# A change to a kernel

A Trainium2 kernel in raw Bass. Each change is traced through the code before it is run; then its result is given, and at the end why.

## The inputs

From the reference program:

~~~python
D_MODEL = 2048
BATCH = 1
SEQ = 256
DEPTH = 1
CHUNK = 64
N_MEM = 256
MIX_WIDTH = D_MODEL
W_A = MIX_WIDTH // 2
G_A = 8
GA_DIM = W_A // G_A
SGU_BLOCK = 128
W_B = MIX_WIDTH - W_A
H_B = 8
DH_B = W_B // H_B
Q_BLOCK = 128
X_HEADS = 4
X_DH = D_MODEL // X_HEADS
D_FF = 5632
EPS = 1e-6
kernel_name = "hybrid_sgu_stickbreak_macaron_block"
_drawn_inputs = setup_inputs
def setup_inputs(seed: int = 0) -> dict:
    key = jax.random.key(seed)
    ks = jax.random.split(key, 32)
    f32 = jnp.float32
    def w(k, shape, fan_in):
        return jax.random.normal(k, shape, f32) * (fan_in ** -0.5)
    def gain(k, shape):
        return 1.0 + 0.05 * jax.random.normal(k, shape, f32)
    L = DEPTH
    return {
        "x": jax.random.normal(ks[0], (BATCH, SEQ, D_MODEL), f32),
        "mem": jax.random.normal(ks[1], (BATCH, N_MEM, D_MODEL), f32),
        "ffn1_norm": gain(ks[2], (L, D_MODEL)),
        "ffn1_w_in": w(ks[3], (L, D_MODEL, 2 * D_FF), D_MODEL),
        "ffn1_w_out": w(ks[4], (L, D_FF, D_MODEL), D_FF),
        "mix_norm": gain(ks[5], (L, D_MODEL)),
        "w_mix_in": w(ks[6], (L, D_MODEL, 2 * W_A + 3 * W_B), D_MODEL),
        "ln_v_gain": gain(ks[7], (L, W_A)),
        "ln_v_bias": 0.02 * jax.random.normal(ks[8], (L, W_A), f32),
        "spatial_w": w(ks[9], (L, G_A, SGU_BLOCK, SGU_BLOCK), SGU_BLOCK),
        "spatial_b": 1.0 + 0.1 * jax.random.normal(ks[10], (L, G_A, SGU_BLOCK), f32),
        "gnorm_a": gain(ks[11], (L, W_A)),
        "gnorm_b": gain(ks[12], (L, W_B)),
        "w_mix_out": w(ks[13], (L, MIX_WIDTH, D_MODEL), MIX_WIDTH),
        "cross_norm": gain(ks[14], (L, D_MODEL)),
        "mem_norm": gain(ks[15], (L, D_MODEL)),
        "w_cq": w(ks[16], (L, D_MODEL, D_MODEL), D_MODEL),
        "w_ckv": w(ks[17], (L, D_MODEL, 2 * D_MODEL), D_MODEL),
        "w_co": w(ks[18], (L, D_MODEL, D_MODEL), D_MODEL),
        "ffn2_norm": gain(ks[19], (L, D_MODEL)),
        "ffn2_w_in": w(ks[20], (L, D_MODEL, 2 * D_FF), D_MODEL),
        "ffn2_w_out": w(ks[21], (L, D_FF, D_MODEL), D_FF),
        "final_norm": gain(ks[22], (D_MODEL,)),
    }
def setup_inputs(seed=0):
    import zlib
    import numpy as np
    out = dict(_drawn_inputs(seed))
    spreads = {}
    factors = {'ln_v_gain': 3.582,
     'ln_v_bias': 8.0,
     'cross_norm': 8.0,
     'mem_norm': 8.0,
     'ffn2_norm': 4.025}
    for name, (base, spread) in spreads.items():
        noise = np.random.default_rng([zlib.crc32(name.encode()), seed]).standard_normal(out[name].shape)
        drawn = base * np.exp(spread * noise) if base else spread * noise
        out[name] = __import__('jax').numpy.asarray(drawn.astype(out[name].dtype))
    for name, factor in factors.items():
        out[name] = (out[name] * factor).astype(out[name].dtype)
    return out
~~~

## The kernel

This version passes the check below. Parts that the changes do not touch are left out, as marked.

~~~python
from contextlib import ExitStack
import concourse.bass as bass
from concourse import mybir
from concourse.alu_op_type import AluOpType as ALU
P = 128
D = 2048
TOK = 256
FF = 5632
W_GROUP = 1024
HEADS_B = 8
EPS = 1e-6
CH = 512
NT = TOK // P
UK = 2
RING = 4
DC = D // CH
KT = D // P
# ... lines 18 to 25 stand in the diff
CKV = MIX_IN + 10 * U8
MIX_OUT = CKV + 2 * DC * U8
CQ = MIX_OUT + DC * U8
CO = CQ + DC * U8
FFN2_IN = CO + DC * U8
FFN2_OUT = FFN2_IN + 2 * FJ * U8
UNITS = FFN2_OUT + DC * U22
# ... lines 33 to 39 stand in the diff
         ("h3", DC), ("hid2", FJ)]
AUX = ["sgu0", "sgu1"]
# ... lines 42 to 49 left out
GAIN_AT = {}
# ... lines 51 to 55 left out
VALUES = [("bv", 2), ("cv", DC)]
def number(order, name, k=0):
    n = 0
    for other, count in order:
        if other == name:
            return n + k
        n += count
    raise KeyError(name)
def split_number(name, k=0):
# ... lines 65 to 78 stand in the diff
    if u >= RING or not after_long:
# ... lines 80 to 88 left out
def encoder_block(nc, x, x_cols, mem, mem_cols, gain_cols, ws_cols, ffn1_w_in, ffn1_w_out, w_mix_in,
# ... lines 90 to 94 left out
    AX = mybir.AxisListType.X
    ctx = ExitStack()
    with ctx:
        def sb(name, shape, dt=f32, scope=ctx):
            return scope.enter_context(nc.sbuf_tensor(name, shape, dt))
        def sem(name):
            return ctx.enter_context(nc.semaphore(name))
        def stat(name):
            return STATS.index(name)
        ident = sb("ident", [P, P])
        tri = sb("tri", [P, P])
        ones = sb("ones", [P, P])
        later = sb("later", [P, P])
# ... lines 108 to 114 stand in the diff
        mv = sb("mv", [P, 8, 2])
# ... lines 116 to 122 stand in the diff
        b_hi = sb("b_hi", [P, KT, TOK], f32r)
        b_lo = sb("b_lo", [P, KT, TOK], f32r)
        raw = sb("raw", [P, RING, UK, CH])
        w_hi = sb("w_hi", [P, RING, UK, CH], f32r)
        w_lo = sb("w_lo", [P, RING, UK, CH], f32r)
        stage = sb("stage", [P, NT, CH])
        memq = sb("memq", [P, NT, CH])
        row_gain = sb("row_gain", [P, 2, W_GROUP])
        junk = sb("junk", [P, CH])
# ... lines 132 to 134 left out
            x_t = sb("x_t", [P, KT, TOK], f32, region)
# ... lines 136 to 140 left out
        with ExitStack() as region:
            qk_t = sb("qk_t", [P, 2 * HEADS_B, TOK], f32, region)
            uv = sb("uv", [P, NT, 2 * W_GROUP], f32, region)
            with ExitStack() as inner:
# ... lines 145 to 148 left out
                sp_lo = sb("sp_lo", [P, 2, 384], f32r, inner)
                with ExitStack() as early:
                    ws_t = sb("ws_t", [P, 8, P], f32, early)
# ... lines 152 to 164 stand in the diff
        aux = ctx.enter_context(nc.psum_tensor("aux", [P, 2, CH], f32))
        aux4 = aux[:].rearrange("p a (b n) -> p (a b) n", b=2)
        w_loaded = [sem(f"w_loaded{r}") for r in range(RING)]
        w_hi_done = sem("w_hi_done")
        w_lo_done = sem("w_lo_done")
        w_used = sem("w_used")
# ... lines 171 to 173 left out
        turned = sem("turned")
        t_hi = sem("t_hi")
        t_read = sem("t_read")
        aux_full = sem("aux_full")
        aux_read = sem("aux_read")
# ... lines 179 to 185 stand in the diff
        mem_t_in = [sem(f"mem_t_in{q}") for q in range(DC)]
# ... lines 187 to 189 left out
        ln_in = sem("ln_in")
# ... lines 191 to 196 stand in the diff
        staged = sem("staged")
        gelu_done = sem("gelu_done")
        val_done = sem("val_done")
# ... lines 200 to 202 left out
        stat_in = sem("stat_in")
        stat_out = sem("stat_out")
# ... lines 205 to 218 left out
        yb_done = sem("yb_done")
# ... lines 220 to 229 stand in the diff
        act_self = sem("act_self")
# ... lines 231 to 236 left out
        def _(eng):
# ... lines 238 to 247 stand in the diff
                              ).then_inc(w_loaded[u % RING], 16)
            def send(turn, src, ready, count):
                eng.wait_ge(ready, count)
                eng.dma_start(bounce[bass.ds(turn, 1)].rearrange("a (t p) n -> p (a t) n", p=P), src
                              ).then_inc(sent, 16)
            def fetch(turn, first=False):
                eng.wait_ge(sent, 16 * turn + 16)
# ... lines 255 to 354 left out
            ffn_out(ffn2_w_out, FFN2_OUT, "hid2", FFN2_IN, None)
            def store(t, cols):
                eng.dma_start(out[0, t * P:(t + 1) * P, cols], h[:, t, cols]).then_inc(out_stored, 16)
# ... lines 358 to 367 stand in the diff
            def chain(ins):
# ... lines 369 to 382 stand in the diff
                eng.wait_ge(stat_in, k + 1)
                eng.tensor_tensor(rstd[:, k, 0:n], tot[:, k, 0:n], minus_half[:, 0:n], ALU.pow
                                  ).then_inc(stat_out, 1)
            def affine(half):
                cols = slice(half * CH, (half + 1) * CH)
                v = uv[:, :, W_GROUP + half * CH:W_GROUP + (half + 1) * CH]
                eng.wait_ge(v_norm, half + 1)
# ... lines 390 to 435 left out
                last.then_inc(ex_masked, 1)
# ... lines 437 to 444 stand in the diff
            def chain(ins):
                steps[0] += 1
                ins.then_inc(act_self, 1)
                eng.wait_ge(act_self, steps[0])
            def split(base, n, u, length=U8, after_long=False, wait=True):
                loads = slot_loads(base, u % RING) + u // RING + rate(u, length) * n
                eng.wait_ge(w_loaded[u % RING], 16 * loads + 16)
# ... lines 452 to 454 left out
            def fill_hi(ready, count, dst, gain=None):
                eng.wait_ge(ready, count)
                if gain is None:
                    eng.activation(dst, tp[:], ACT.Copy).then_inc(t_hi, 1)
                    return
                for i in range(4):
                    last = eng.activation(dst[:, i], tp[:, i], ACT.Copy,
                                          scale=gains[:, bass.ds(gain + i, 1)])
                last.then_inc(t_hi, 1)
# ... lines 464 to 470 left out
            def mem_part_hi(q):
                eng.wait_ge(mem_t_in[q], 16)
                for k in range(4 * q, 4 * q + 4):
                    last = eng.activation(b_hi[:, k], mem_t[:, k], ACT.Copy,
                                          scale=gains[:, GAIN_AT["mem_norm"] + k:
                                                      GAIN_AT["mem_norm"] + k + 1])
                last.then_inc(mem_hi, 1)
            def squares(name, n, src):
# ... lines 479 to 488 stand in the diff
                squares(name, n, h[:, :, bass.ds(CH * n, CH)])
            def to_stage(first, acc_at, rs, free, count):
                eng.wait_ge(w_used, first + U8)
                eng.wait_ge(free, count)
# ... lines 493 to 523 left out
            def ffn_out(base, hid, name, h_hi, gain):
# ... lines 525 to 528 left out
                with eng.Fori(1, DC) as n:
                    for u in range(U22):
# ... lines 531 to 534 left out
                        if u == U8 + 1 and h_hi is not None:
                            fill_hi(turned, number(TURNS, name) + n,
# ... lines 537 to 543 stand in the diff
                eng.wait_ge(gains_in, 16)
                for p in range(2 * U8):
# ... lines 546 to 552 stand in the diff
                        eng.wait_ge(w_loaded[0], 16)
                        eng.activation(w_hi[:, 0, 1], raw[:, 0, 1], ACT.Copy).then_inc(w_hi_done, 1)
# ... lines 555 to 560 stand in the diff
                        eng.wait_ge(x_in[q], 16)
                        squares("x", q, h[:, :, q * CH:(q + 1) * CH])
# ... lines 563 to 565 left out
            def gelu(c, done):
                eng.wait_ge(w_used, done)
# ... lines 568 to 571 left out
            for c in range(10):
                first = MIX_IN + U8 * c
                for u in range(U8):
                    split(MIX_IN, c, u, after_long=c == 0)
                    if u == 0 and c == 2:
                        eng.wait_ge(stat_out, stat("h1") + 1)
# ... lines 578 to 580 left out
                    if u == 1 and 5 <= c <= 6:
                        eng.wait_ge(ya_done, c - 4)
# ... lines 583 to 591 stand in the diff
                                             else number(TURNS, "h1", 3) + 1))
# ... lines 593 to 642 left out
            def exponentials(head):
                eng.wait_ge(nmax_done, head + 1)
                for t in range(NT):
# ... lines 646 to 657 stand in the diff
                        exponentials(c - 2)
                    if u == 3 and c >= 1:
                        if c == 1:
# ... lines 661 to 668 stand in the diff
                        fill_hi(t_full, number(PE_FILLS, "h2") + 1, b_hi[:, 3 * 4:4 * 4],
                                GAIN_AT["cross_norm"] + 3 * 4)
            def turned_h3_hi(k):
                fill_hi(turned, number(TURNS, "h3", k) + 1, b_hi[:, 4 * k:4 * k + 4],
# ... lines 673 to 678 stand in the diff
                    to_stage(CQ + U8 * 3, 1, "h2", sent, 16 * number(TURNS, "cq2") + 16)
# ... lines 680 to 694 left out
            def first_pair_of_h3(silu):
# ... lines 696 to 702 left out
                        turned_h3_hi(DC - 1)
# ... lines 704 to 730 stand in the diff
            def chain(ins):
                steps[0] += 1
                ins.then_inc(dve_self, 1)
                eng.wait_ge(dve_self, steps[0])
            def split(u, count):
                eng.wait_ge(w_hi_done, count + 1)
                eng.tensor_tensor(w_lo[:, u % RING], raw[:, u % RING], w_hi[:, u % RING].bitcast(f32),
                                  ALU.subtract).then_inc(w_lo_done, 1)
            def fill_lo(split_fill, dst, hi, gain=None):
                eng.wait_ge(t_hi, split_fill + 1)
                if gain is None:
                    eng.tensor_tensor(dst, tp[:], hi.bitcast(f32), ALU.subtract).then_inc(t_read, 1)
                    return
                for i in range(4):
                    last = eng.scalar_tensor_tensor(
                        out=dst[:, i], in0=tp[:, i], scalar=gains[:, bass.ds(gain + i, 1)],
                        in1=hi[:, i].bitcast(f32), op0=ALU.mult, op1=ALU.subtract)
                last.then_inc(t_read, 1)
# ... lines 749 to 764 left out
            def turn(k, dst):
                eng.wait_ge(fetched, 64 * k + 64)
                eng.transpose(dst.rearrange("p k (b j) -> p b k j", j=32),
                              xs.rearrange("p b (k i) -> p b k i", i=32)).then_inc(turned, 1)
            def turn_fill(name, n, k):
                eng.wait_ge(t_read, number(FILLS, name) + n)
                turn(k, tp[:])
# ... lines 772 to 860 left out
            def first_pair_of_x():
                for p in range(2 * U8):
                    if p == 0:
                        for k, ready in ((0, first_hi), (1, t_hi)):
                            eng.wait_ge(ready, 1)
                            eng.scalar_tensor_tensor(
                                out=a_lo[:, k], in0=x_t[:, k], scalar=gains[:, k:k + 1],
                                in1=a_hi[:, k].bitcast(f32), op0=ALU.mult, op1=ALU.subtract
                                ).then_inc((first_lo, t_read)[k], 1)
                            eng.wait_ge((first_hi, w_hi_done)[k], 2 - k)
                            eng.tensor_tensor(w_lo[:, 0, k], raw[:, 0, k], w_hi[:, 0, k].bitcast(f32),
                                              ALU.subtract).then_inc((first_lo, w_lo_done)[k], 1)
# ... lines 873 to 878 stand in the diff
            hidden = ffn_in(FFN1_IN, "x", first_pair_of_x, "hid1", b_hi, b_lo)
            ffn_out(FFN1_OUT, hidden, "hid1", "h1", a_hi, a_lo, GAIN_AT["mix_norm"])
            def normalise_v(half):
                v = uv[:, :, W_GROUP + half * CH:W_GROUP + (half + 1) * CH]
                k = stat(f"ln{half}")
                eng.wait_ge(gelu_done, half + 1)
# ... lines 885 to 916 left out
            for c in range(10):
                first = MIX_IN + U8 * c
                for u in range(U8):
# ... lines 920 to 924 left out
                    if u == 1 and c == 7:
                        eng.wait_ge(stat_out, stat("ya") + 1)
                        for t in range(NT):
# ... lines 928 to 934 stand in the diff
                    if u == 3 and c == 0:
# ... lines 936 to 1040 left out
            def row_maxima(head):
                eng.wait_ge(aux_full, AUX.index(f"s{head}") + 1)
                chain(eng.tensor_reduce(out=nmax[:], in_=aux4[:, 0:NT], axis=AX, op=ALU.max))
                eng.tensor_scalar(nmax[:], nmax[:], -float(CH) ** -0.5, None, ALU.mult).then_inc(nmax_done, 1)
            def normalise(head):
                eng.wait_ge(prob_exp, head + 1)
                chain(eng.reciprocal(esum[:], esum[:]))
                for t in range(NT):
                    last = eng.tensor_scalar(prob[:, t], prob[:, t], esum[:, t:t + 1], None, ALU.mult)
# ... lines 1050 to 1065 stand in the diff
                    split(u, first + u)
                    if u == 0 and c == 0:
                        turn_fill("h2", DC - 2, number(TURNS, "h2", DC - 2))
                    if u == 1 and c == 0:
# ... lines 1070 to 1081 stand in the diff
                        residual(first, 1, DC - 1)
# ... lines 1083 to 1086 left out
            def turned_h3(c, u):
# ... lines 1088 to 1090 left out
                if (c, u) in H3_AT:
                    k = H3_AT.index((c, u))
                    fill_lo(split_number("h3", k), b_lo[:, 4 * k:4 * k + 4],
# ... lines 1094 to 1099 stand in the diff
                    row_maxima(2 + u // U8)
# ... lines 1101 to 1107 stand in the diff
                for u in range(U8):
# ... lines 1109 to 1131 left out
            ffn_out(FFN2_OUT, hidden, "hid2", "out", None, None, None)
            def last_residual(t, cols):
# ... lines 1134 to 1165 stand in the diff
                eng.wait_ge(w_lo_done, unit + 1)
                for i in range(UK):
                    x_hi, x_lo = k_of(i)
                    for t in range(NT):
                        dst = acc[:, bass.ds(NT * acc_at + t, 1), :]
                        rows = slice(t * P, (t + 1) * P)
# ... lines 1172 to 1231 left out
            def fill_h(name, res, n):
# ... lines 1233 to 1241 stand in the diff
                    for k in tiles:
                        for t in range(NT):
                            last = eng.matmul(acc[:, NT * side + t], x[:, k, t * P:(t + 1) * P],
                                              w[:, p % RING, k - UK * u], start=start and k == 0, stop=False)
                    return last
                eng.wait_ge(*x_hi_in)
                eng.wait_ge(*w_hi_in)
                part(a_hi, w_hi, start=True)
                eng.wait_ge(*x_lo_in)
                part(a_lo, w_hi)
                eng.wait_ge(*w_lo_in)
                return part(a_hi, w_lo)
            def first_pair_of_x():
                by_part(0, [0], (first_hi, 1), (first_hi, 2), (first_lo, 1), (first_lo, 2))
# ... lines 1256 to 1261 stand in the diff
                        continue
                    eng.wait_ge(t_read, number(FILLS, "x", u) + 1)
# ... lines 1264 to 1345 left out
            for c in range(DC):
                first = MIX_OUT + U8 * c
                if c < 2:
                    eng.wait_ge(staged, number(STAGED, "ck", 2 + c) + 1)
                else:
                    eng.wait_ge(res_done, number(RESIDUAL, "h2", c - 2) + 1)
                for u in range(U8):
                    if c == 0 and u % 2 == 0:
# ... lines 1354 to 1365 stand in the diff
                for m in range(NT):
                    for t in range(NT):
                        last = eng.transpose(aux4[:, 2 + m, t * P:(t + 1) * P],
# ... lines 1369 to 1380 stand in the diff
                if c < 2:
                    eng.wait_ge(res_done, number(RESIDUAL, "h2", 2 + c) + 1)
                else:
                    eng.wait_ge(staged, number(STAGED, "cq", c - 2) + 1)
                for u in range(U8):
                    if c == 0 and u % 2 == 0:
                        eng.wait_ge(t_read, number(FILLS, "h2", u // 2) + 1)
                    unit_d(first, u, b_hi, b_lo, c % 2)
                    if u == 2 and c == 0:
                        fill_h("h2", "h2", DC - 1)
                    if u == 1 and c >= 2:
# ... lines 1392 to 1398 stand in the diff
                if (c, u) == (1, 0):
                    eng.wait_ge(staged, number(STAGED, "cq", 3) + 1)
                if u % 2 == 0 and c == 0:
                    eng.wait_ge(aux_read, AUX.index(f"o{u // 2}") + 1)
                products(CO + pos, pos % RING,
                         lambda i: (a_hi[:, UK * u + i], a_lo[:, UK * u + i]), c, u == 0, u == U8 - 1)
                if pos % U8 == 1:
# ... lines 1406 to 1412 stand in the diff
                for u in range(U8):
                    unit_d(CO + U8 * c, u, a_hi, a_lo, c % 2)
# ... lines 1415 to 1420 left out
    turned = np.arange(CH).reshape(4, 4, 32).transpose(1, 0, 2).reshape(-1)
# ... lines 1422 to 1433 left out
        for col in cols_of[name] if name in cols_of else ():
# ... lines 1435 to 1438 left out
    def chunks(cols, length=U8):
# ... lines 1440 to 1446 left out
        "mem": inputs["mem"], "mem_cols": k_tiles(inputs["mem"][0].T),
# ... lines 1448 to 1476 left out
~~~

## The check

Each version is built for the chip and then run in the instruction-level simulator with its race detector on. The run must end, and the outputs must be finite and agree with the reference within bounds. A version can fail by a data race, a semaphore race, a deadlock, NaN or inf, wrong values, a read of memory that it has not written, or a refusal by the build. The simulator fills memory that was never written with NaN and refuses most reads of bytes that still belong to an earlier tile.

## Change 1, to the kernel above

~~~diff
--- before.py
+++ after.py
@@ -18,8 +18,9 @@
 U8 = KT // UK
 FKT = FF // P
 U22 = FKT // UK
-WARM = 8
+WARM = 9
 FJ = FF // CH
+OUT_SCALE = float(D) ** -0.5
 FFN1_IN = 0
 FFN1_OUT = FFN1_IN + 2 * FJ * U8
 MIX_IN = FFN1_OUT + DC * U22
@@ -33,7 +34,7 @@
 MIX_COLS = [1024, 1536, 0, 512, 2048, 3072, 2560, 3584, 4096, 4608]
 CKV_COLS = [D + CH * c for c in range(DC)] + [CH * c for c in range(DC)]
 FILLS = [("x", U8), ("hid1", FJ), ("h1", DC), ("ya0", 1), ("ya1", 1), ("yb0", 1), ("yb1", 1),
-         ("h2", DC), ("h3", DC), ("hid2", FJ)]
+         ("h2", DC)] + [(f"cq{k}", 1) for k in range(DC)] + [("h3", DC), ("hid2", FJ)]
 PE_FILLS = [("h2", 1)]
 TURNS = [("hid1", FJ), ("h1", DC), ("qk", 4), ("ya0", 1), ("ya1", 1), ("ck0", 1), ("yb0", 1),
          ("ck1", 1), ("yb1", 1), ("ck2", 1), ("ck3", 1), ("h2", DC - 1)] + [(f"cq{k}", 1) for k in range(DC)] + [
@@ -65,14 +66,17 @@
     return number(FILLS, name, k)
 Y_FILLS = ["ya0", "ya1", "yb0", "yb1"]
 Y_AT = [(0, 4), (1, 4), (6, 4), (7, 4)]
+MEM_AT = [(1, 6), (3, 2), (4, 2), (5, 0)]
 H3_AT = [(2, 7), (3, 1), (4, 1)]
 Y_GAINS = [GAIN_AT["gnorm_a"], GAIN_AT["gnorm_a"] + 4, GAIN_AT["gnorm_b"], GAIN_AT["gnorm_b"] + 4]
 FIRST_PAIR = ([(side, u) for u in range(5) for side in range(2)] + [(0, u) for u in range(5, U8)]
               + [(1, u) for u in range(5, U8)])
 X_AT = [FIRST_PAIR.index((0, u)) for u in range(U8)]
+HALVED = 3
 HEAD_PAIR = ([(0, u) for u in range(U8 - 2)] + [(1, u) for u in range(5)] + [(0, u) for u in range(U8 - 2, U8)]
              + [(1, u) for u in range(5, U8)])
 HEAD_END = HEAD_PAIR.index((0, U8 - 1)) + 1
+OUT_DVE = [slice(0, 256), slice(256, 2 * CH), slice(3 * CH, D)]
 CO_PAIR = [(c, 2 * head + i) for heads in ((0, 1), (2,), (3,)) for c in range(2) for head in heads
            for i in range(2)]
 def ring_distance(u, after_long):
@@ -108,7 +112,7 @@
         gains = sb("gains", [P, N_GAINS])
         minus_half = sb("minus_half", [P, 8])
         sq = sb("sq", [P, stat("out0"), NT, DC])
-        out_sq = sb("out_sq", [P, NT, DC + 1])
+        out_sq = sb("out_sq", [P, NT, DC + 2])
         tot = sb("tot", [P, len(STATS), 8])
         rstd = sb("rstd", [P, len(STATS), 8])
         bn = sb("bn", [P, 8, 6])
@@ -116,7 +120,7 @@
         nmax = sb("nmax", [P, NT])
         esum = sb("esum", [P, NT])
         first_exp = sb("first_exp", [P, 1])
-        sb("gap", [P, 16])
+        sb("gap", [P, 14])
         h = sb("h", [P, NT, D])
         a_hi = sb("a_hi", [P, KT, TOK], f32r)
         a_lo = sb("a_lo", [P, KT, TOK], f32r)
@@ -152,13 +156,21 @@
                 with ExitStack() as late:
                     sp_hi = sb("sp_hi", [P, 2, 384], f32r, late)
             with ExitStack() as inner:
-                cq_t = sb("cq_t", [P, 4, TOK], f32, inner)
+                q_hi = sb("q_hi", [P, 4, TOK], f32r, inner)
+                q_lo = sb("q_lo", [P, 4, TOK], f32r, inner)
                 prob = sb("prob", [P, NT, TOK], f32, inner)
-                prob_t = sb("prob_t", [P, NT, TOK], f32, inner)
+                p_hi = sb("p_hi", [P, NT, TOK], f32r, inner)
+                p_lo = sb("p_lo", [P, NT, TOK], f32r, inner)
+                k_lo = sb("k_lo", [P, 4, TOK], f32r, inner)
+                v_lo = sb("v_lo", [P, NT, CH], f32r, inner)
         mem_k = qk_t
         xs = memq[:].rearrange("p t n -> p (t n)").rearrange("p (b n) -> p b n", n=P)
         bounce = nc.dram_tensor("bounce", (sum(n for _, n in TURNS), TOK, CH), f32, kind="Internal").ap()
         mem_v = uv
+        def k_hi(head):
+            return a_hi[:, 4 * head:4 * head + 4]
+        def v_hi(head):
+            return a_lo[:, 4 * head:4 * head + 4].rearrange("p (m b) n -> p m (b n)", m=NT)
         final_gain = row_gain[:].rearrange("p a n -> p (a n)").rearrange("p (a n) -> p a n", a=1)
         acc = ctx.enter_context(nc.psum_tensor("acc", [P, 2 * NT, CH], f32))
         tp = ctx.enter_context(nc.psum_tensor("tp", [P, 4, TOK], f32))
@@ -179,7 +191,7 @@
         o_hi = sem("o_hi")
         x_in = [sem(f"x_in{q}") for q in range(DC)]
         first_x_in = sem("first_x_in")
-        first_w_in = sem("first_w_in")
+        first_w_in = [sem(f"first_w_in{p}") for p in range(HALVED)]
         first_hi = sem("first_hi")
         first_lo = sem("first_lo")
         x_t_in = [sem(f"x_t_in{u}") for u in range(U8)]
@@ -191,6 +203,7 @@
         ws_in = sem("ws_in")
         mem_in = sem("mem_in")
         fin_in = sem("fin_in")
+        ones_set = sem("ones_set")
         consts = sem("consts")
         silu_done = sem("silu_done")
         hid_done = sem("hid_done")
@@ -220,10 +233,18 @@
         nmax_done = sem("nmax_done")
         prob_exp = sem("prob_exp")
         prob_done = sem("prob_done")
+        k_hi_done = sem("k_hi_done")
+        k_lo_done = sem("k_lo_done")
+        v_hi_done = sem("v_hi_done")
+        v_lo_done = sem("v_lo_done")
+        p_hi_done = sem("p_hi_done")
         last_ready = sem("last_ready")
         last_done = sem("last_done")
         last_sq = sem("last_sq")
         last_scaled = sem("last_scaled")
+        eps_set = sem("eps_set")
+        out_stat = sem("out_stat")
+        out_rstd = sem("out_rstd")
         out_act = sem("out_act")
         out_dve = sem("out_dve")
         out_stored = sem("out_stored")
@@ -238,10 +259,11 @@
             def load(w, index, first, u, after_long=False, wait=True):
                 if wait:
                     eng.wait_ge(w_lo_done, first + (u - ring_distance(u, after_long) + 1))
-                elif u == 0:
-                    eng.dma_start(x_t[:, 0], x_cols[:, 0]).then_inc(first_x_in, 16)
-                    eng.dma_start(raw[:, 0, 0], w[0, :, 0:CH]).then_inc(first_w_in, 16)
-                    eng.dma_start(raw[:, 0, 1], w[0, :, CH:2 * CH]).then_inc(w_loaded[0], 16)
+                elif u < HALVED:
+                    if u == 0:
+                        eng.dma_start(x_t[:, 0], x_cols[:, 0]).then_inc(first_x_in, 16)
+                    eng.dma_start(raw[:, u, 0], w[u, :, 0:CH]).then_inc(first_w_in[u], 16)
+                    eng.dma_start(raw[:, u, 1], w[u, :, CH:2 * CH]).then_inc(w_loaded[u], 16)
                     return
                 eng.dma_start(raw[:, u % RING].rearrange("p k n -> p (k n)"),
                               w[bass.ds(index, 1)].rearrange("a p n -> p (a n)")
@@ -358,10 +380,10 @@
             for n in range(DC):
                 eng.wait_ge(out_act, n + 1)
                 store(0, slice(n * CH, n * CH + CH))
-            for n in range(2):
+            for n, cols in enumerate(OUT_DVE):
                 eng.wait_ge(out_dve, n + 1)
-                store(1, slice(n * 768, n * 768 + 768))
-            eng.wait_ge(out_stored, 16 * (DC + 3))
+                store(1, cols)
+            eng.wait_ge(out_stored, 16 * (DC + 4))
         @block.gpsimd
         def _(eng):
             steps = [0]
@@ -369,14 +391,16 @@
                 steps[0] += 1
                 ins.then_inc(pool_self, 1)
                 eng.wait_ge(pool_self, steps[0])
+            eng.memset(ones[:], 1.0).then_inc(ones_set, 1)
             chain(eng.memset(ident[:], 0.0))
             eng.affine_select(out=ident[:], in_=ident[:], compare_op=ALU.not_equal, fill=1.0, base=0,
                               pattern=[[-1, P]], channel_multiplier=1).then_inc(consts, 1)
-            chain(eng.memset(ones[:], 1.0))
+            eng.wait_ge(ones_set, 1)
             eng.affine_select(out=tri[:], in_=ones[:], compare_op=ALU.is_ge, fill=0.0, base=0,
                               pattern=[[-1, P]], channel_multiplier=1).then_inc(consts, 1)
             eng.affine_select(out=later[:], in_=ones[:], compare_op=ALU.is_gt, fill=0.0, base=0,
                               pattern=[[1, P]], channel_multiplier=-1).then_inc(consts, 1)
+            eng.memset(out_sq[:, :, 0:1], EPS).then_inc(eps_set, 1)
             chain(eng.memset(minus_half[:], -0.5))
             def rstd_of(name, n):
                 k = stat(name)
@@ -437,8 +461,11 @@
             rstd_of("yb", NT)
             rstd_of("h2", NT)
             rstd_of("h3", NT)
-            rstd_of("out0", 1)
-            rstd_of("out1", 1)
+            for t in range(NT):
+                k = stat(f"out{t}")
+                eng.wait_ge(out_stat, t + 1)
+                eng.tensor_tensor(rstd[:, k, 0:1], tot[:, k, 0:1], minus_half[:, 0:1], ALU.pow
+                                  ).then_inc(out_rstd, 1)
         @block.scalar
         def _(eng):
             steps = [0]
@@ -479,10 +506,11 @@
                 if name != "x" or n > 0:
                     eng.wait_ge(sq_done, number(SQUARES, name) + n)
                 for t in range(NT):
-                    sums = out_sq[:, t] if name == "out" else sq[:, stat(name), t]
+                    sums = out_sq[:, t, 1:] if name == "out" else sq[:, stat(name), t]
                     if t:
                         eng.wait_ge(half_squared, number(SQUARES, name) + n + 1)
-                    eng.activation(junk[:], src[:, t], ACT.Square, accum_out=sums[:, bass.ds(n, 1)]
+                    eng.activation(junk[:], src[:, t], ACT.Square, scale=OUT_SCALE if name == "out" else 1.0,
+                                   accum_out=sums[:, bass.ds(n, 1)]
                                    ).then_inc((half_squared, sq_done)[t], 1)
             def residual_squares(name, n):
                 eng.wait_ge(res_done, number(RESIDUAL, name) + n + 1)
@@ -537,7 +565,7 @@
                                     h_hi[:, bass.ds(4 * n - 4, 4), :], gain - 4 + 4 * n)
             eng.dma_start(gains[:], gain_cols[:]).then_inc(gains_in, 16)
             eng.dma_start(x_t[:, 1], x_cols[:, 1]).then_inc(x_t_in[0], 16)
-            eng.wait_ge(consts, 2)
+            eng.wait_ge(ones_set, 1)
             eng.activation(nmax[:, 0:1], ones[:, 0:1], ACT.Copy).then_inc(act_self, 1)
             steps[0] += 1
             def first_pair_of_x(silu):
@@ -546,7 +574,7 @@
                     if p == 0:
                         eng.wait_ge(first_x_in, 16)
                         eng.activation(a_hi[:, 0], x_t[:, 0], ACT.Copy, scale=gains[:, 0:1]).then_inc(first_hi, 1)
-                        eng.wait_ge(first_w_in, 16)
+                        eng.wait_ge(first_w_in[0], 16)
                         eng.activation(w_hi[:, 0, 0], raw[:, 0, 0], ACT.Copy).then_inc(first_hi, 1)
                         eng.wait_ge(x_t_in[0], 16)
                         eng.activation(a_hi[:, 1], x_t[:, 1], ACT.Copy, scale=gains[:, 1:2]).then_inc(t_hi, 1)
@@ -555,6 +583,12 @@
                         continue
                     if p in X_AT:
                         x_hi(X_AT.index(p))
+                    if p < HALVED:
+                        eng.wait_ge(first_w_in[p], 16)
+                        eng.activation(w_hi[:, p, 0], raw[:, p, 0], ACT.Copy).then_inc(first_hi, 1)
+                        eng.wait_ge(w_loaded[p], 16)
+                        eng.activation(w_hi[:, p, 1], raw[:, p, 1], ACT.Copy).then_inc(w_hi_done, 1)
+                        continue
                     split(FFN1_IN, p // U8, p % U8, wait=p >= RING)
                     if 10 <= p < 10 + DC:
                         q = p - 10
@@ -583,9 +617,10 @@
                         squares("ya", c - 5, uv[:, :, (c - 5) * CH:(c - 4) * CH])
                     if u == 3 and 2 <= c <= 4:
                         gelu(c - 1, first)
-                    if u == 6 and 1 <= c <= 4:
-                        eng.wait_ge(mem_in, 16 * c)
-                        squares("mem", c - 1, memq[:])
+                    if (c, u) in MEM_AT:
+                        q = MEM_AT.index((c, u))
+                        eng.wait_ge(mem_in, 16 * q + 16)
+                        squares("mem", q, memq[:])
                     if u == 3 and 5 <= c <= 8:
                         to_stage(first - U8, (c - 1) % 2, "h1",
                                  sent, 16 * (number(TURNS, "qk", c - 6) + 1 if c > 5
@@ -646,12 +681,30 @@
                     last = eng.activation(prob[:, t], aux4[:, t], ACT.Exp, bias=nmax[:, t:t + 1],
                                           scale=float(CH) ** -0.5, accum_out=esum[:, t:t + 1])
                 last.then_inc(prob_exp, 1)
+            def keys_hi(head):
+                eng.wait_ge(w_used, CQ)
+                eng.wait_ge(turned, number(TURNS, f"ck{head}") + 1)
+                eng.activation(k_hi(head), mem_k[:, 4 * head:4 * head + 4], ACT.Copy).then_inc(k_hi_done, 1)
+            def values_hi(head):
+                eng.wait_ge(w_used, CQ)
+                eng.wait_ge(val_done, number(VALUES, "cv", head) + 1)
+                eng.activation(v_hi(head), mem_v[:, :, CH * head:CH * head + CH], ACT.Copy
+                               ).then_inc(v_hi_done, 1)
+            def queries_hi(head):
+                if head:
+                    eng.wait_ge(aux_full, AUX.index(f"s{head - 1}") + 1)
+                fill_hi(turned, number(TURNS, f"cq{head}") + 1, q_hi[:])
+            def prob_t_hi(head):
+                eng.wait_ge(aux_full, AUX.index(f"pt{head}") + 1)
+                eng.activation(p_hi[:], aux4[:, 2:4], ACT.Copy).then_inc(p_hi_done, 1)
             def head_out_hi(head):
                 eng.wait_ge(aux_full, AUX.index(f"o{head}") + 1)
                 eng.activation(a_hi[:, 4 * head:4 * head + 4], aux4, ACT.Copy).then_inc(o_hi, 1)
             for c in range(DC):
                 for u in range(U8):
                     split(CQ, c, u)
+                    if u == 0 and c >= 2:
+                        values_hi(c - 2)
                     if u == 1 and c == 0:
                         turned_h2_hi(DC - 2)
                     if u == 2 and c >= 2:
@@ -661,8 +714,14 @@
                             eng.wait_ge(stat_out, stat("h2") + 1)
                         to_stage(CQ + U8 * (c - 1), (c - 1) % 2, "h2", sent,
                                  16 * number(TURNS, "ck3" if c == 1 else f"cq{c - 2}") + 16)
+                    if u == 4 and c:
+                        keys_hi(c - 1)
+                    if u == 5 and c >= 2:
+                        prob_t_hi(c - 2)
                     if u == 6 and c >= 2:
                         head_out_hi(c - 2)
+                    if u == 7 and c:
+                        queries_hi(c - 1)
                     if u == 4 and c == 0:
                         residual_squares("h2", DC - 1)
                     if u == 6 and c == 0:
@@ -673,6 +732,14 @@
                         GAIN_AT["ffn2_norm"] + 4 * k)
             for u in range(2 * U8):
                 split(CO, 0, u)
+                if u % U8 == 0:
+                    values_hi(2 + u // U8)
+                if u == 4:
+                    keys_hi(3)
+                if u == 7:
+                    queries_hi(3)
+                if u % U8 == 5:
+                    prob_t_hi(2 + u // U8)
                 if u == 2:
                     exponentials(2)
                 if u == 3:
@@ -704,27 +771,26 @@
                 silu(FFN2_IN + HEAD_END)
             ffn_in(FFN2_IN, "h3", first_pair_of_h3, "hid2", a_hi)
             ffn_out(FFN2_OUT, "hid2", "out", None, None)
-            def last_square(t, half, cols):
-                eng.wait_ge(last_done, (1, 2, 3)[t + half])
-                if t + half:
-                    eng.wait_ge(last_sq, t + half)
+            def last_square(t, count, cols):
+                eng.wait_ge(last_done, count)
+                if t:
+                    eng.wait_ge(last_sq, 1)
                 eng.activation(junk[:, cols], h[:, t, slice(D - CH + cols.start, D - CH + cols.stop)],
-                               ACT.Square, accum_out=out_sq[:, t, DC - 1 + half:DC + half]
+                               ACT.Square, scale=OUT_SCALE, accum_out=out_sq[:, t, DC:DC + 1]
                                ).then_inc(last_sq, 1)
-            last_square(0, 0, slice(0, CH))
-            eng.wait_ge(stat_out, stat("out0") + 1)
+            last_square(0, 1, slice(0, CH))
+            eng.wait_ge(out_rstd, 1)
             for n in range(DC):
                 if n == DC - 1:
                     eng.wait_ge(last_scaled, 1)
                 src = stage[:, 0] if n == DC - 1 else h[:, 0, n * CH:(n + 1) * CH]
                 eng.activation(h[:, 0, n * CH:(n + 1) * CH], src, ACT.Copy,
                                scale=rstd[:, stat("out0"), 0:1]).then_inc(out_act, 1)
-            last_square(1, 0, slice(0, CH // 2))
-            last_square(1, 1, slice(CH // 2, CH))
-            eng.wait_ge(stat_out, stat("out1") + 1)
-            eng.wait_ge(last_scaled, 2)
-            chain(eng.activation(h[:, 1, D - CH:D], stage[:, 1], ACT.Copy, scale=rstd[:, stat("out1"), 0:1]))
-            eng.dma_start(out[0, P:2 * P, D - CH:D], h[:, 1, D - CH:D]).then_inc(out_stored, 16)
+            last_square(1, 2, slice(0, CH // 2))
+            eng.wait_ge(out_rstd, 2)
+            cols = slice(2 * CH, 3 * CH)
+            chain(eng.activation(h[:, 1, cols], h[:, 1, cols], ACT.Copy, scale=rstd[:, stat("out1"), 0:1]))
+            eng.dma_start(out[0, P:2 * P, cols], h[:, 1, cols]).then_inc(out_stored, 16)
         @block.vector
         def _(eng):
             steps = [0]
@@ -873,6 +939,14 @@
                         continue
                     if p in X_AT:
                         x_lo(X_AT.index(p))
+                    if p < HALVED:
+                        eng.wait_ge(first_hi, 2 + p)
+                        eng.tensor_tensor(w_lo[:, p, 0], raw[:, p, 0], w_hi[:, p, 0].bitcast(f32),
+                                          ALU.subtract).then_inc(first_lo, 1)
+                        eng.wait_ge(w_hi_done, p + 1)
+                        eng.tensor_tensor(w_lo[:, p, 1], raw[:, p, 1], w_hi[:, p, 1].bitcast(f32),
+                                          ALU.subtract).then_inc(w_lo_done, 1)
+                        continue
                     split(p, p)
                     if p == 10 + DC:
                         mean_square("x", DC, D)
@@ -928,7 +1002,7 @@
                             y = uv[:, t, 0:W_GROUP]
                             last = eng.tensor_scalar(y, y, rstd[:, stat("ya"), t:t + 1], None, ALU.mult)
                         last.then_inc(ya_done, 1)
-                    if u == 2 and c == 5:
+                    if u == 4 and c == 5:
                         mean_square("mem", DC, D)
                     if u == 2 and c == 6:
                         mean_square("ya", 2, W_GROUP)
@@ -1050,16 +1124,30 @@
                 chain(last)
                 eng.sem_inc(prob_done, 1)
                 eng.sem_inc(aux_read, 1)
-            def copy_prob_t(head):
-                eng.wait_ge(aux_full, AUX.index(f"pt{head}") + 1)
-                eng.tensor_copy(prob_t[:], aux4[:, 2:4]).then_inc(aux_read, 1)
+            def prob_t_lo(head):
+                eng.wait_ge(p_hi_done, head + 1)
+                eng.tensor_tensor(p_lo[:], aux4[:, 2:4], p_hi[:].bitcast(f32), ALU.subtract
+                                  ).then_inc(aux_read, 1)
+            def keys_lo(head):
+                eng.wait_ge(k_hi_done, head + 1)
+                if head:
+                    eng.wait_ge(aux_full, AUX.index(f"s{head - 1}") + 1)
+                eng.tensor_tensor(k_lo[:], mem_k[:, 4 * head:4 * head + 4], k_hi(head).bitcast(f32),
+                                  ALU.subtract).then_inc(k_lo_done, 1)
+            def values_lo(head):
+                eng.wait_ge(v_hi_done, head + 1)
+                if head:
+                    eng.wait_ge(aux_full, AUX.index(f"o{head - 1}") + 1)
+                eng.tensor_tensor(v_lo[:], mem_v[:, :, CH * head:CH * head + CH],
+                                  v_hi(head).bitcast(f32), ALU.subtract).then_inc(v_lo_done, 1)
             def head_out_lo(head):
                 eng.wait_ge(o_hi, head + 1)
                 g = 4 * head
                 eng.tensor_tensor(a_lo[:, g:g + 4], aux4, a_hi[:, g:g + 4].bitcast(f32), ALU.subtract
                                   ).then_inc(aux_read, 1)
             def turn_q(head):
-                turn(number(TURNS, f"cq{head}"), cq_t[:])
+                turn_fill(f"cq{head}", 0, number(TURNS, f"cq{head}"))
+                fill_lo(split_number(f"cq{head}"), q_lo[:], q_hi[:])
             for c in range(DC):
                 first = CQ + U8 * c
                 for u in range(U8):
@@ -1070,12 +1158,16 @@
                         turned_h2_lo(DC - 2)
                     if u == 7 and c >= 1:
                         turn_q(c - 1)
+                    if u == 1 and c >= 2:
+                        values_lo(c - 2)
+                    if u == 4 and c:
+                        keys_lo(c - 1)
                     if u == 2 and c >= 2:
                         row_maxima(c - 2)
                     if u == 3 and c >= 2:
                         normalise(c - 2)
                     if u == 5 and c >= 2:
-                        copy_prob_t(c - 2)
+                        prob_t_lo(c - 2)
                     if u == 6 and c >= 2:
                         head_out_lo(c - 2)
                     if u == 3 and c == 0:
@@ -1094,6 +1186,10 @@
                             b_hi[:, 4 * k:4 * k + 4], GAIN_AT["ffn2_norm"] + 4 * k)
             for u in range(2 * U8):
                 split(u, CO + u)
+                if u % U8 == 1:
+                    values_lo(2 + u // U8)
+                if u == 4:
+                    keys_lo(3)
                 if u == 7:
                     turn_q(3)
                 if u % U8 == 2:
@@ -1101,7 +1197,7 @@
                 if u % U8 == 3:
                     normalise(2 + u // U8)
                 if u % U8 == 5:
-                    copy_prob_t(2 + u // U8)
+                    prob_t_lo(2 + u // U8)
                 if u % U8 == 6:
                     head_out_lo(2 + u // U8)
             for c in range(2, DC):
@@ -1134,32 +1230,35 @@
                 c = h[:, t, slice(D - CH + cols.start, D - CH + cols.stop)]
                 eng.scalar_tensor_tensor(out=c, in0=acc[:, NT + t, cols], scalar=0.5, in1=c, op0=ALU.mult,
                                          op1=ALU.add).then_inc(last_done, 1)
-            def last_scale(t):
-                eng.wait_ge(last_done, (1, 3)[t])
-                eng.tensor_tensor(stage[:, t], h[:, t, D - CH:D], final_gain[:, 0, D - CH:D], ALU.mult
-                                  ).then_inc(last_scaled, 1)
-            def last_mean_square(t, parts, squares_done):
+            def last_mean(t, parts):
                 eng.wait_ge(sq_done, number(SQUARES, "out", DC - 2) + 1)
-                eng.wait_ge(last_sq, squares_done)
+                eng.wait_ge(eps_set, 1)
+                eng.wait_ge(last_sq, t + 1)
                 k = stat(f"out{t}")
-                chain(eng.tensor_reduce(out=tot[:, k, 0:1], in_=out_sq[:, t, 0:parts], axis=AX,
-                                        op=ALU.add))
-                eng.tensor_scalar(tot[:, k, 0:1], tot[:, k, 0:1], 1.0 / D, EPS, ALU.mult, ALU.add
-                                  ).then_inc(stat_in, 1)
+                eng.tensor_reduce(out=tot[:, k, 0:1], in_=out_sq[:, t, 0:1 + parts], axis=AX, op=ALU.add
+                                  ).then_inc(out_stat, 1)
             eng.wait_ge(last_ready, 1)
             last_residual(0, slice(0, CH))
-            last_scale(0)
-            last_mean_square(0, DC, 1)
+            eng.wait_ge(last_done, 1)
+            eng.tensor_tensor(stage[:, 0], h[:, 0, D - CH:D], final_gain[:, 0, D - CH:D], ALU.mult
+                              ).then_inc(last_scaled, 1)
+            last_mean(0, DC)
             eng.wait_ge(last_ready, 2)
             last_residual(1, slice(0, CH // 2))
             last_residual(1, slice(CH // 2, CH))
-            last_scale(1)
-            last_mean_square(1, DC + 1, 3)
-            eng.wait_ge(stat_out, stat("out1") + 1)
-            for n in range(2):
-                cols = slice(n * 768, n * 768 + 768)
+            eng.wait_ge(last_done, 3)
+            half = h[:, 1, D - CH // 2:D]
+            chain(eng.scalar_tensor_tensor(out=stage[:, 1, 0:CH // 2], in0=half, scalar=1.0 / D, in1=half,
+                                           op0=ALU.mult, op1=ALU.mult, accum_out=out_sq[:, 1, DC + 1:DC + 2]))
+            last_mean(1, DC + 1)
+            eng.wait_ge(out_rstd, 2)
+            for cols in OUT_DVE[:2]:
                 eng.tensor_scalar(h[:, 1, cols], h[:, 1, cols], rstd[:, stat("out1"), 0:1], None, ALU.mult
                                   ).then_inc(out_dve, 1)
+            cols = OUT_DVE[2]
+            eng.scalar_tensor_tensor(out=h[:, 1, cols], in0=h[:, 1, cols], scalar=rstd[:, stat("out1"), 0:1],
+                                     in1=final_gain[:, 0, cols], op0=ALU.mult, op1=ALU.mult
+                                     ).then_inc(out_dve, 1)
         @block.tensor
         def _(eng):
             def products(unit, slot, k_of, acc_at, start, stop):
@@ -1233,9 +1332,10 @@
                 eng.wait_ge(res_done, number(RESIDUAL, res, n) + 1)
                 eng.wait_ge(t_read, number(FILLS, name, n))
                 fill(lambda k, t: h[:, t, CH * n + k * P:CH * n + (k + 1) * P])
-            eng.wait_ge(consts, 2)
+            eng.wait_ge(ones_set, 1)
             for _ in range(WARM):
                 eng.matmul(aux[:, 0, 0:P], ones[:], ones[:], start=True, stop=True)
+            eng.wait_ge(consts, 2)
             def by_part(p, tiles, x_hi_in, w_hi_in, x_lo_in, w_lo_in):
                 side, u = FIRST_PAIR[p]
                 def part(x, w, start=False):
@@ -1256,6 +1356,12 @@
                 by_part(0, [1], (t_hi, 1), (w_hi_done, 1), (t_read, 1), (w_lo_done, 1)).then_inc(w_used, 1)
                 for p in range(1, 2 * U8):
                     side, u = FIRST_PAIR[p]
+                    if p < HALVED:
+                        x_hi_in, x_lo_in = (t_hi, u + 1), (t_read, u + 1)
+                        by_part(p, [UK * u], x_hi_in, (first_hi, 2 + p), x_lo_in, (first_lo, 2 + p))
+                        by_part(p, [UK * u + 1], x_hi_in, (w_hi_done, p + 1), x_lo_in, (w_lo_done, p + 1)
+                                ).then_inc(w_used, 1)
+                        continue
                     if p < 6:
                         by_part(p, [UK * u, UK * u + 1], (t_hi, u + 1), (w_hi_done, p + 1), (t_read, u + 1),
                                 (w_lo_done, p + 1)).then_inc(w_used, 1)
@@ -1354,12 +1460,19 @@
                         eng.wait_ge(t_read, number(FILLS, Y_FILLS[u // 2]) + 1)
                     unit_d(first, u, a_hi, a_lo, c % 2)
             def scores(head):
-                eng.wait_ge(turned, number(TURNS, f"cq{head}") + 1)
+                eng.wait_ge(t_hi, split_number(f"cq{head}") + 1)
+                eng.wait_ge(k_lo_done, head + 1)
                 eng.wait_ge(aux_read, AUX.index(f"s{head}"))
                 for t in range(NT):
+                    rows = slice(t * P, (t + 1) * P)
                     for k in range(4):
-                        last = eng.matmul(aux4[:, t], cq_t[:, k, t * P:(t + 1) * P],
-                                          mem_k[:, 4 * head + k], start=k == 0, stop=k == 3)
+                        eng.matmul(aux4[:, t], q_hi[:, k, rows], k_hi(head)[:, k], start=k == 0, stop=False)
+                        eng.matmul(aux4[:, t], q_hi[:, k, rows], k_lo[:, k], start=False, stop=False)
+                    if t == 0:
+                        eng.wait_ge(t_read, number(FILLS, f"cq{head}") + 1)
+                    for k in range(4):
+                        last = eng.matmul(aux4[:, t], q_lo[:, k, rows], k_hi(head)[:, k], start=False,
+                                          stop=k == 3)
                 last.then_inc(aux_full, 1)
             def transpose_probs(head):
                 eng.wait_ge(prob_done, head + 1)
@@ -1369,12 +1482,19 @@
                                              prob[:, t, m * P:(m + 1) * P], ident[:])
                 last.then_inc(aux_full, 1)
             def head_out(head):
-                eng.wait_ge(aux_read, AUX.index(f"o{head}"))
+                eng.wait_ge(aux_read, AUX.index(f"pt{head}"))
+                eng.wait_ge(p_hi_done, head + 1)
+                eng.wait_ge(v_lo_done, head + 1)
                 for k in range(4):
-                    col = head * CH + k * P
+                    cols = slice(k * P, (k + 1) * P)
                     for m in range(NT):
-                        last = eng.matmul(aux4[:, k], mem_v[:, m, col:col + P], prob_t[:, m],
-                                          start=m == 0, stop=m == NT - 1)
+                        eng.matmul(aux4[:, k], v_hi(head)[:, m, cols], p_hi[:, m], start=m == 0, stop=False)
+                        eng.matmul(aux4[:, k], v_lo[:, m, cols], p_hi[:, m], start=False, stop=False)
+                    if k == 0:
+                        eng.wait_ge(aux_read, AUX.index(f"o{head}"))
+                    for m in range(NT):
+                        last = eng.matmul(aux4[:, k], v_hi(head)[:, m, cols], p_lo[:, m], start=False,
+                                          stop=m == NT - 1)
                 last.then_inc(aux_full, 1)
             for c in range(DC):
                 first = CQ + U8 * c
@@ -1392,7 +1512,7 @@
                         transpose_probs(c - 2)
                     if u == 2 and c >= 2:
                         head_out(c - 2)
-                    if u == 5 and c >= 1:
+                    if u == 6 and c >= 1:
                         scores(c - 1)
             eng.wait_ge(staged, number(STAGED, "cq", 2) + 1)
             for pos, (c, u) in enumerate(CO_PAIR):
@@ -1406,7 +1526,7 @@
                     transpose_probs(2 + pos // U8)
                 if pos % U8 == 2:
                     head_out(2 + pos // U8)
-                if pos == 5:
+                if pos == 6:
                     scores(3)
             for c in range(2, DC):
                 eng.wait_ge(res_done, number(RESIDUAL, "h3", c - 2) + 1)
~~~

### Trace

1. Hunks in order.
- Constants: WARM 9, OUT_SCALE, MEM_AT, HALVED=3, OUT_DVE; FILLS gains cq0..cq3 between h2 and h3.
- SBUF: out_sq gains one column, gap shrinks by two, and the attention scope becomes q_hi, q_lo, prob, p_hi, p_lo, k_lo, v_lo. k_hi aliases a_hi and v_hi aliases a_lo.
- Semaphores: first_w_in[3], ones_set, k/v/p done, eps_set, out_stat, out_rstd.
- SP: the first three weight units load in halves; seven output stores instead of six.
- Pool: ones is set first, EPS goes into out_sq, and a separate out rstd loop appears.
- ACT: scaled squares, halved splits, moved mem squares, hi halves for attention, new tail.
- DVE: halved splits, lo halves, mem mean at (5,4), new tail.
- PE: earlier warm-up, halved p<3, three-product scores and head_out, scores moved to u==6 and pos 6.

2. Space. out_sq grows by NT*4 = 8 bytes and gap shrinks by 8, so neighbours keep their addresses. The attention scope goes from 4+2+2 = 8 KiB to 4+4+2+2+2+4+4 = 22 KiB. Visible large buffers: h 16, a and b 64, raw/w_hi/w_lo 48, stage and memq 8, row_gain 8, junk 2, four constants 2, giving 148 KiB. With qk_t 16, uv 16 and 22 the sum is 202 KiB, or 206848 bytes, against about 208 KiB usable. The small stats buffers are a few hundred bytes each. N_GAINS and lines 132 to 134 are left out, so an exact total cannot be formed; the printed part leaves about 6,000 bytes.

3. Halved weights. FIRST_PAIR starts (0,0),(1,0),(0,1). first_hi: p=0 gives 2, p=1 gives 3, p=2 gives 4. DVE waits `first_hi, 2 + p` = 3, 4. first_lo likewise reaches 2, 3, 4, and PE waits (first_lo, 2+p). w_hi_done reaches p+1 after the second half, as does w_lo_done. Does reloading raw[:, p] race with the first half's reader? DVE is strict FIFO, and w_lo_done comes from the later half. Each w_loaded[p] still receives exactly one 16, so later slot counts are unchanged.

4. PSUM start in by_part. For p=1, tile 0 sends `start and k == 0` to the two side-1 banks; the second call has k=1 and does not clear. For p=2, k is 2 and 3, no start. x readiness for p=2 is t_hi 2, t_read 2, from x_hi(1) and x_lo(1), both before the weights. The order is sound.

5. Constants. ones_set is raised by the memset itself. Pool, ACT and PE wait on it, and PE waits consts 2 before ident is needed. tri and later are issued after `eng.wait_ge(ones_set, 1)`. Each reader sees written bytes.

6. Mem squares move from (1,6),(2,6),(3,6),(4,6) to (1,6),(3,2),(4,2),(5,0). Could SP block on sq_done for a quarter before loading the weight ACT needs to reach that square? The mem loads lie in the left-out lines, so this stays open. What prints: (5,0) precedes the ya square of c=5, keeping SQUARES order, and precedes the qk staging at u=3, so the reuse of memq as xs for qk follows it in ACT order. The mean at (5,4) follows, and ya's mean is at (6,2), so the stat order holds.

7. Keys. Is a_hi free? `eng.wait_ge(w_used, CQ)` covers all MIX_OUT units, and CQ reads b_hi/b_lo. keys_hi(0) at (1,4) needs turned ck0, which is before h2. keys_lo(h) waits k_hi_done, and for h>0 aux_full of s{h-1}, so k_lo's reader is finished. head_out_hi(h) overwrites k_hi(h) only after aux_full o{h}, later than scores(h) on PE. CO before head 3's results reads tiles 0 to 11 only, so k_hi(3) in 12 to 15 is untouched.

8. Values. a_lo[:,4h:4h+4] regrouped is [P,2,512], contiguous, with the same shape as mem_v's slice. values_lo(h) waits v_hi_done and o{h-1}. head_out_lo overwrites v_hi(h) after o_hi, itself after aux_full o{h}. No reader is left.

9. Queries. turn_fill("cq0") waits t_read = number(FILLS,"cq0"), all h2 fills done; DVE turns into tp, ACT writes q_hi, DVE writes q_lo. ACT waits s{h-1} before reusing q_hi, and q_lo inherits this through t_hi. h3's numbers shift with FILLS, and cq3 at CO u=7 precedes h3's first at (2,7). split_number's printed return uses FILLS.

10. Deadlock around scores. At c=1 PE stops after unit 6 needing ACT and DVE at u=7. Those splits need slot 3's previous unit, (1,3), which is used. At c=2, scores(1) also needs o0 read at DVE u=6, reachable. In CO, pos 6 needs keys at u=4, o2 read at u=6 and queries at u=7, which need w_used through pos 3. All are reachable.

11. Deadlock around head_out. After unit 1, transpose_probs needs normalise at DVE u=3. After unit 2, head_out needs p_hi_done from ACT u=5, whose split needs unit 1 used. v_lo at DVE u=1 needs ACT u=0. keys_lo at DVE u=4 needs s{c-2} from PE (c-1,6), past. At pos 10, ACT u=13 needs pos 9 used, which holds; pos 12 needs DVE u=14, after pos 10. No cycle.

12. PSUM. aux4[:,0:2] is bank 0 and 2:4 is bank 1. Does head_out's early k=0 collide with DVE's read for p_lo? It writes bank 0 while DVE reads bank 1; bank 0's scores are released by `aux_read >= index(pt)`. k=1..3 follow the wait for o's index. In scores, t=0 finishes q_lo before t=1's start clears the bank's bits. Likewise each k group in head_out ends before the next start. p_hi reuse follows aux_full pt{h}, which is after o{h-1}.

13. Tail. OUT_SCALE squared is 1/D, and EPS sits in column 0. Loop squares fill 1 to 3, last_square fills 4, DVE's `accum_out` fills 5 for t=1. The reduces read 0:5 and 0:6, all written, with eps_set, sq_done and last_sq waits. Whether scalar_tensor_tensor's accum_out sums is a builder matter the Trainium skill does not say. last_done runs 1, 2, 3, matching. The in-place write of 1536:2048 follows last_sq 2 and applies the gain once; 0:1536 are scaled by rstd as for t=0. ACT takes 1024:1536 and DVE the rest, disjoint. Stores: 4+3+1 = 8 = DC+4.

14. Weighing. No printed line yields a fault. The riskiest new access is k_hi/v_hi living in a_hi/a_lo, closed by `eng.wait_ge(w_used, CQ)` and the aux_full waits. What remains is the unseen placement of the mem loads (hang), the uncounted small buffers, and the accumulate form. The forecast is that the version will pass.

Verdict before the run: it passes the check (chance of passing: 82 in 100).

### Result

The version passed the check. It also gave the right result on a Trainium2 chip.

## Why change 1 passed

A near version deadlocked:

~~~text
DeadlockException: Deadlock detected!
simulate(): machine quiescent with 62 timeline(s) still parked — deadlock:
  core 0 I-1828: parked on SemWait { wait: SyncWait { sync_type: semaphore, id: 155, ant_name: Some("stat_in"), wait_mode: sem_ge_imm, wait_value: Some(5), wait_reg: None }, receive_overhead_ns: 35 }
  core 0 I-2753: parked on SemWait { wait: SyncWait { sync_type: semaphore, id: 153, ant_name: Some("sq_done"), wait_mode: sem_ge_imm, wait_value: Some(12), wait_reg: None }, receive_overhead_ns: 8 }
[cut]
~~~

From that version to this one:

~~~diff
--- before.py
+++ after.py
@@ -67,5 +67,5 @@
 Y_FILLS = ["ya0", "ya1", "yb0", "yb1"]
 Y_AT = [(0, 4), (1, 4), (6, 4), (7, 4)]
-MEM_AT = [(1, 6), (3, 2), (4, 2), (5, 2)]
+MEM_AT = [(1, 6), (3, 2), (4, 2), (5, 0)]
 H3_AT = [(2, 7), (3, 1), (4, 1)]
 Y_GAINS = [GAIN_AT["gnorm_a"], GAIN_AT["gnorm_a"] + 4, GAIN_AT["gnorm_b"], GAIN_AT["gnorm_b"] + 4]
~~~

The near version puts the fourth mem square at (5, 2). In the scalar stream, the ya square of c=5 sits under `if u == 1 and 5 <= c <= 6:`, followed by `eng.wait_ge(ya_done, c - 4)` and `squares("ya", c - 5, ...)`, so it comes first. `squares` begins with `eng.wait_ge(sq_done, number(SQUARES, name) + n)`.

With four squares each for x, h1 and mem before ya (inferred, as the SQUARES list is not printed), ya's first wait is 12. That is the value in the message for I-2753. Only three mem squares have been issued by then, so `sq_done` is at 11, and the twelfth increment lies behind the wait in the same in-order stream. ACT waits on itself. The mem mean then never runs, and the Pool rstd wait `eng.wait_ge(stat_in, k + 1)` stays at 5, likely the mem statistic. The message names no engines.

Here `MEM_AT = [(1, 6), (3, 2), (4, 2), (5, 0)]` places the fourth square ahead of (5, 1), in counter order, and the mean follows at `if u == 4 and c == 5:`. The code before change 1 had the fourth square at (4, 6). The rule comes from the code: one cumulative counter whose increments each stand behind a wait for all lower ones, as in `squares`, needs its increments issued in numbered order.

The trace in hindsight. The forecast was right. Step 6 decided it: "(5,0) precedes the ya square of c=5, keeping SQUARES order" is exactly what separates this version from the deadlocked one, though the step gave its question to SP loads and never ran the (5, 2) case. Steps 2, 6 and 13 leaned on parts left open: small buffers, the mem loads, and the accumulate form. The pass settles the space doubt, the mem-load hang and the meaning of `accum_out`, and the correct run on the chip agrees. Step 14 named the k_hi/v_hi aliasing as riskiest; no run shows it failing.

To carry over. When work that increments a shared cumulative semaphore moves within an unrolled loop, list that engine's instructions in issue order and check that every numbered wait comes after all lower-numbered increments from the same stream, and that the other engines' waits on the moved statistic can still be reached and met.
